# A change to a kernel

A Trainium2 kernel in raw Bass. Each change is traced through the code before it is run; then its result is given, and at the end why.

## The inputs

From the reference program:

~~~python
D_MODEL = 1024
BATCH = 1
SEQ = 512
DEPTH = 1
CHUNK = 64
EPS = 1e-6
GMLP_BLOCK = 128
GMLP_GROUPS = 4
GMLP_GROUP_DIM = 128
GMLP_WIDTH = GMLP_GROUPS * GMLP_GROUP_DIM
HG_HEADS = 8
HG_DK = 128
HG_DV = D_MODEL // HG_HEADS
HG_WIDTH = HG_HEADS * HG_DK
HG_VWIDTH = HG_HEADS * HG_DV
N_BRANCH = 2
D_FF = 4 * D_MODEL
IN_SPLITS = (GMLP_WIDTH, GMLP_WIDTH, HG_WIDTH, HG_WIDTH, HG_VWIDTH, HG_VWIDTH, D_MODEL, D_MODEL)
IN_COLS = sum(IN_SPLITS)
DEPTH_2 = 2
N_A = DEPTH_2 // 2
N_B = DEPTH_2 - N_A
N_HEADS = 16
HEAD_DIM = D_MODEL // N_HEADS
CONV_W = 3
D_FF_2 = 2816
Q_BLOCK = 128
_drawn_inputs = setup_inputs
def setup_inputs(seed=0):
    out = dict(first_inputs(seed))
    for name, value in second_inputs(seed + 1).items():
        if name != "x":
            out[name + "_2"] = value
    return out
def setup_inputs(seed=0):
    import zlib
    import numpy as np
    out = dict(_drawn_inputs(seed))
    spreads = {}
    factors = {'gmlp_ln_g': 3.265,
     'gmlp_ln_b': 8.0,
     'gmlp_bs': 2.757,
     'hg_norm_g': 2.942,
     'attn_norm_2': 3.383,
     'ffn_norm_2': 5.384,
     'kv_norm_2': 28.985,
     'k_norm_2': 31.997,
     'q_norm_2': 27.439}
    for name, (base, spread) in spreads.items():
        noise = np.random.default_rng([zlib.crc32(name.encode()), seed]).standard_normal(out[name].shape)
        drawn = base * np.exp(spread * noise) if base else spread * noise
        out[name] = __import__('jax').numpy.asarray(drawn.astype(out[name].dtype))
    for name, factor in factors.items():
        out[name] = (out[name] * factor).astype(out[name].dtype)
    return out
~~~

## The kernel

This version passes the check below. Parts that the changes do not touch are left out, as marked.

~~~python
from contextlib import ExitStack, contextmanager
import numpy as np
import concourse.bass as bass
from concourse import mybir
P = 128
SEQ = 512
D = 1024
DT = D // P
GROUPS = 4
HEADS_H = 8
D_FF1 = 4 * D
FF1_CHUNKS = D_FF1 // D
D_FF2 = 2816
FF2_TILES = D_FF2 // P
FF2_CHUNKS = (8, 8, 6)
HEADS_A = 16
HEAD_DIM = 64
EPS = 1e-6
BLK = SEQ // P
HALVES = (64, 32, 16, 8, 4, 2, 1)
LEVELS = len(HALVES)
NEG = -1e30
EXP_AND_LOG = 6
ARENA = 17328
RING = 3
FEED = 2
FILL = {0: [("zu", i) for i in range(4)], 8: [("gb", 6), ("gb", 7), ("upa", 0), ("upa", 1), ("upa", 2)]}
# ... lines 28 to 31 left out
ORDER = [("zv", i) for i in range(4)]
# ... lines 33 to 40 left out
AT = {key: i for i, key in enumerate(ORDER)}
START = {name: i for (name, n), i in AT.items() if n == 0}
N_PANELS = len(ORDER)
LEVEL_GROUPS = ((0, 1), (2, 3), (4, 5), (6,))
GROUPS_L = len(LEVEL_GROUPS)
CONST_COLS, LATE_COLS, PARAM_COLS = {}, {}, {}
# ... lines 47 to 51 left out
N_CONST = _at
LATE = _at = CONST_COLS["reset"][0]
# ... lines 54 to 56 left out
N_LATE = _at - LATE
# ... lines 58 to 64 left out
N_PARAM = _at
# ... lines 66 to 68 left out
HID_HEADS, HID_MIX, HID_FF1, HID_CONV, HID_FFN0, HID_ATTN, HID_FFN1 = 0, 8, 16, 48, 56, 78, 86
class Steps:
    def __init__(self, eng, sem):
        self.eng, self.sem, self.n = eng, sem, 0
    def done(self, ins):
        ins.then_inc(self.sem, 1)
        self.n += 1
        return ins
    def wait(self):
        self.eng.wait_ge(self.sem, self.n)
def build(nc, xT, panels, const, late, param, rows, ws, outT):
    F, R, BF = mybir.dt.float32, mybir.dt.float32r, mybir.dt.bfloat16
    ALU, AX = mybir.AluOpType, mybir.AxisListType
    ACT = mybir.ActivationFunctionType
    ctx = ExitStack()
    with ctx:
        def sb(name, shape, dt=F):
            return ctx.enter_context(nc.sbuf_tensor(name, shape, dt))
        def sem(name):
            return ctx.enter_context(nc.semaphore(name))
# ... lines 89 to 94 left out
        b_hi = sb("b_hi", [P, DT, SEQ], R)
        b_lo = sb("b_lo", [P, DT, SEQ], R)
        A, B = (a_hi, a_lo), (b_hi, b_lo)
# ... lines 98 to 104 left out
        def c(name):
            a, n = (CONST_COLS if name in CONST_COLS else LATE_COLS)[name]
            return consts[:, a:a + n]
        def gain(name, i=0):
            a, _ = PARAM_COLS[name]
            return params[:, a + i:a + i + 1]
        used = [0]
        def take(*shape):
            n = int(np.prod(shape))
            a = used[0]
            used[0] += n
            assert used[0] <= ARENA, used[0]
            v = arena[:, a:a + n]
            if len(shape) == 2:
                v = v.rearrange("p (a n) -> p a n", a=shape[0])
            return v
# ... lines 121 to 158 left out
        OFF_P = [0, 128, 384, 768]
        OFF_T = [0, 5 * P, 8 * P, 4 * P]
        q_raw, q_n, q_sq, o_all = take(SEQ), take(SEQ), take(SEQ), take(SEQ)
        q_inv = q_sq
        prob, prob_t = [take(1280) for _ in range(2)], take(2, 1280)
        row_neg, row_sum, row_inv = take(2 * BLK), take(2 * BLK), take(2 * BLK)
        logit, logit_a, log_c = (prob_t[:, 0, 0:SEQ], prob_t[:, 0, SEQ:2 * SEQ], prob_t[:, 1, 0:SEQ])
        gate, gate_l = squares, sum_sq
        forget = gm_hi[:, 0, :]
        ps = ctx.enter_context(nc.psum_tensor("ps", [P, 8, SEQ], F))
# ... lines 169 to 175 left out
        x_high, x_low = sem("x_high"), sem("x_low")
        hid_high, hid_low = sem("hid_high"), sem("hid_low")
        squared, summed = sem("squared"), sem("summed")
        sums_ready, sums_read, root_ready = sem("sums_ready"), sem("sums_read"), sem("root_ready")
# ... lines 180 to 193 left out
            "level_made", "level_taken", "kv_made", "states_done"))
        scores_clear = sem("scores_clear")
        spans_done, decays_done, queries_decayed = (sem(n) for n in ("spans_done", "decays_done", "queries_decayed"))
        o_made, o_squared, y_b, cum_done = sem("o_made"), sem("o_squared"), sem("y_b"), sem("cum_done")
        cum_keyed = sem("cum_keyed")
        relu_done, conv_done, silu_done, hid_raw = (sem(n) for n in (
            "relu_done", "conv_done", "silu_done", "hid_raw"))
        k_squared, k_normed, v_copied, v_spread = (sem(n) for n in (
            "k_squared", "k_normed", "v_copied", "v_spread"))
        l_abs, l_log, log_done, forget_high, forget_done = (sem(n) for n in (
            "l_abs", "l_log", "log_done", "forget_high", "forget_done"))
        scored, maxed, exped, scaled, turned_p, copied_even, copied_odd, attended, attn_read = (sem(n) for n in (
            "scored", "maxed", "exped", "scaled", "turned_p", "copied_even", "copied_odd", "attended", "attn_read"))
        q_squared, q_normed, gate_log, gate_arg, gate_done = (sem(n) for n in (
            "q_squared", "q_normed", "gate_log", "gate_arg", "gate_done"))
        def bank_of(p):
            return p if p < GROUPS else p % 2
        def even(buf):
            return buf.rearrange("p (j c n) -> p j c n", j=BLK // 2, c=2)[:, :, 0, :]
        def odd(buf):
            return buf.rearrange("p (j c n) -> p j c n", j=BLK // 2, c=2)[:, :, 1, :]
        def odd_back(buf):
            return buf.rearrange("p (j c n) -> p j c n", j=BLK // 2, c=2)[:, :, 1, ::-1]
        def halves_of(buf):
            return [buf[:, i * SEQ // 2:(i + 1) * SEQ // 2].rearrange("p (j n) -> p j n", j=BLK // 2) for i in (0, 1)]
        block = ctx.enter_context(nc.Block())
        S = START
        SCORES = {(0, 3): (2, 0), (0, 2): (3, 0), (0, 0): (3, 384), (0, 1): (4, 0),
                  (1, 3): (5, 0), (1, 2): (6, 0), (1, 0): (6, 384), (1, 1): (7, 0)}
        SCORE_ORDER = [(side, b) for b in (3, 2, 0, 1) for side in (0, 1)]
        SOFTMAX_ORDER = [(0, 3), (1, 3), (0, 2), (0, 0), (1, 2), (1, 0), (0, 1), (1, 1)]
        SCORES_BEFORE = (1, 2, 5, 5, 6, 6, 7, 8)
        MAXIMA_BEFORE = (1, 2, 4, 4, 6, 6, 7, 8)
        TURNED = [(2, [(0, 0, 0)]), (3, [(0, 3, 0), (0, 1, P)]), (5, [(1, 0, 0)]), (6, [(1, 3, 0), (1, 1, P)]),
                  (7, [(0, 2, 0), (1, 2, 2 * P)])]
        def half_of(side):
            return slice(side * HEAD_DIM, (side + 1) * HEAD_DIM)
        @block.sync
        def _(sp):
            def load(p):
                if p >= RING:
                    sp.wait_ge(w_low, p - RING + 1)
                sp.dma_start(w_raw[:, p % RING, :], panels[p]).then_inc(w_in[p % RING], 16)
            sp.dma_start(params[:], param).then_inc(param_in, 16)
            for m in range(DT):
                sp.dma_start(x[:, m, :], xT[m]).then_inc(x_in[m], 16)
                if m < 2:
                    load(m)
# ... lines 242 to 259 left out
        def _(pool):
            def low(p):
                if p >= N_PANELS:
                    return
                pool.wait_ge(w_high, p + 1)
                if p >= RING:
                    pool.wait_ge(made, p - RING + 1)
                nc.gpsimd.tensor_tensor(w_lo[:, p % RING, :], w_raw[:, p % RING, :], w_hi[:, p % RING, :].bitcast(F),
                                        ALU.subtract).then_inc(w_low, 1)
            for p in range(N_PANELS):
                low(p)
        @block.scalar
        def _(act):
            steps = Steps(act, act_steps)
            def high(p):
                if p >= N_PANELS:
                    return
                act.wait_ge(w_in[p % RING], 16 * (p // RING + 1))
                if p >= RING:
                    act.wait_ge(made, p - RING + 1)
                nc.scalar.copy(w_hi[:, p % RING, :], w_raw[:, p % RING, :]).then_inc(w_high, 1)
            def split(dst, src, scale=None):
                return nc.scalar.activation(dst, src, ACT.Copy, scale=1.0 if scale is None else scale)
            def load_exp_and_log():
                act.add_instruction(mybir.InstLoadActFuncSet(
                    name=nc.get_next_instruction_name(), act_func_set_id=EXP_AND_LOG, ins=[], outs=[]))
            def root(r, src, inv_n, dst):
                act.wait_ge(sums_ready, r + 1)
                nc.scalar.activation(dst, src, ACT.Ln, bias=c("eps"), scale=inv_n).then_inc(sums_read, 1)
                act.wait_ge(sums_read, r + 1)
                nc.scalar.activation(dst, dst, ACT.Exp, scale=-0.5).then_inc(root_ready, 1)
            def stream_root(r):
                load_exp_and_log()
                root(r, ps[:, 7, :], 1.0 / D, inv_rms[:, :])
            def log_sigmoid_part(dst, src, done):
                steps.done(nc.scalar.activation(dst, src, ACT.Abs))
                steps.wait()
                steps.done(nc.scalar.activation(dst, dst, ACT.Exp, scale=-1.0))
                steps.wait()
                nc.scalar.activation(dst, dst, ACT.Ln, bias=1.0).then_inc(done, 1)
            def square_x(s, m):
                if s > 0 or m >= 2:
                    act.wait_ge(summed, 8 * s + m - 1)
                nc.scalar.activation(squares[:, m % 2, :], x[:, m, :], ACT.Square).then_inc(squared, 1)
            def split_x(m, name, to):
                split(to[0][:, m, :], x[:, m, :], gain(name, m)).then_inc(x_high, 1)
# ... lines 306 to 316 left out
            def gelu(t, panel):
                act.wait_ge(evicted, AT[panel] + 1)
                nc.scalar.activation(t, t, ACT.Gelu).then_inc(gelu_done, 1)
# ... lines 320 to 326 left out
            def norm_gmlp():
                act.wait_ge(ln_var, BLK)
                steps.done(nc.scalar.activation(ln_root[:, :], ln_mv[:, :, 1], ACT.Ln, bias=c("eps")))
                steps.wait()
                nc.scalar.activation(ln_inv[:, :], ln_root[:, :], ACT.Exp, scale=-0.5).then_inc(ln_rooted, 1)
            def split_gmlp(groups):
                for gr in groups:
                    act.wait_ge(y_a, gr + 1)
                    split(gm_hi[:, gr, :], zu[:, gr, :]).then_inc(gm_high, 1)
            def head(h, a):
# ... lines 337 to 399 left out
                if a is not None:
                    act.wait_ge(y_b, a + 1)
                    split(b_hi[:, a, :], o_tmp[:, :]).then_inc(hid_high, 1)
                for e in range(1, len(fill)):
                    high(p + 6 + e)
# ... lines 405 to 414 left out
            for m in range(DT):
                act.wait_ge(y_mixed, m + 1)
                if m == 0:
                    act.wait_ge(made, AT["gb", 7] + 1)
                split(a_hi[:, m, :], y[:, m, :]).then_inc(hid_high, 1)
            def residual(p0, s, name, to):
                for m in range(DT):
                    high(p0 + m + FEED)
                    act.wait_ge(evicted, p0 + m + 1)
                    square_x(s, m)
                    split_x(m, name, to)
            residual(S["out1"], S_FFN, "norm_ffn", B)
            def ff1_up(ch):
                p0 = S["ff1"] + 16 * ch
                for m in range(DT):
                    high(p0 + m + FEED)
                    if ch == 0 and m == 0:
                        stream_root(R_FFN)
                    act.wait_ge(hid_raw, 8 * ch + (m + 1))
                    split(a_hi[:, m, :], relu_sq[:, m % 2, :]).then_inc(hid_high, 1)
            for ch in range(FF1_CHUNKS):
                ff1_up(ch)
# ... lines 437 to 459 left out
            for m in range(DT):
# ... lines 461 to 463 left out
                act.wait_ge(hid_raw, m + (8 * FF1_CHUNKS + 1))
                split(a_hi[:, m, :], conv_o[:, m % 2, :]).then_inc(hid_high, 1)
            residual(S["out2"], S_FFN0, "ffn_0", B)
            def ffn(l):
                base = S[f"ffn_{l}"]
                raw0 = 8 * FF1_CHUNKS + DT + l * FF2_TILES
                p0, t0 = base, 0
                for n, size in enumerate(FF2_CHUNKS):
                    for m in range(size):
                        p = p0 + 2 * m
                        high(p + FEED)
                        if n == 0 and m == 0:
                            stream_root(R_FFN1 if l else R_FFN0)
                        act.wait_ge(conv_done, m + (l * FF2_TILES + t0 + 1))
                        nc.scalar.activation(conv_u[:, m % 2, :], conv_u[:, m % 2, :],
                                             ACT.Silu).then_inc(silu_done, 1)
                        high(p + FEED + 1)
                        act.wait_ge(hid_raw, m + (raw0 + t0 + 1))
                        split((b_hi if l else a_hi)[:, m, :], conv_o[:, m % 2, :]).then_inc(hid_high, 1)
                    p0 += 2 * size
                    t0 += size
                    if n == len(FF2_CHUNKS) - 1 and l == 0:
                        residual(p0, S_ATTN1, "kv", B)
                    else:
                        for m in range(DT):
                            high(p0 + m + FEED)
                    p0 += DT
            ffn(0)
            def root_k(m):
                if m > 0:
                    act.wait_ge(k_normed, m)
                root(R_K + m, ps[:, 7, :], 1.0 / HEAD_DIM, k_inv[:, :])
            for m in range(DT):
                high(S["k"] + m + FEED)
                if m == 0:
                    stream_root(R_ATTN1)
# ... lines 500 to 503 left out
            for m in range(DT):
                high(S["v"] + m + FEED)
                if m == 0:
                    root_k(DT - 1)
# ... lines 508 to 511 left out
                split_x(m, "attn_1", A)
            high(S["f"] + FEED)
            act.wait_ge(l_abs, 1)
            steps.done(nc.scalar.activation(logit_a, logit_a, ACT.Exp, scale=-1.0))
            steps.wait()
            nc.scalar.activation(logit_a, logit_a, ACT.Ln, bias=1.0).then_inc(l_log, 1)
            def forget_rows():
                act.wait_ge(log_done, 1)
                split(forget, log_c).then_inc(forget_high, 1)
            def softmax(a):
                for (side, b), before in zip(SOFTMAX_ORDER, MAXIMA_BEFORE):
                    bk, at = SCORES[side, b]
                    act.wait_ge(maxed, a * 2 * BLK + before)
                    nc.scalar.activation(prob[side][:, OFF_P[b]:OFF_P[b] + P * (b + 1)], ps[:, bk, at:at + P * (b + 1)],
                                         ACT.Exp, bias=row_neg[:, side * BLK + b:side * BLK + b + 1],
                                         accum_out=row_sum[:, side * BLK + b:side * BLK + b + 1]).then_inc(exped, 1)
            def copy_prob(a):
                for side in range(2):
                    act.wait_ge(turned_p, a * len(TURNED) + 2 * side + 1)
                    nc.scalar.copy(prob_t[:, side, 0:SEQ], ps[:, 5 if side else 2, :]).then_inc(copied_even, 1)
                act.wait_ge(turned_p, a * len(TURNED) + 5)
                nc.scalar.copy(prob_t[:, :, OFF_T[2]:], ps[:, 7, :].rearrange("p (s n) -> p s n", s=2)).then_inc(copied_even, 1)
            def pair(m, a):
                p = S["qg"] + 2 * m if m is not None else None
                if m is not None:
                    high(p + FEED)
                if a is not None:
                    softmax(a)
                if m is not None:
                    act.wait_ge(evicted, p + 1)
                    nc.scalar.activation(q_sq[:, :], q_raw[:, :], ACT.Square).then_inc(q_squared, 1)
                    high(p + FEED + 1)
                    root(R_Q + m, ps[:, 4, :], 1.0 / HEAD_DIM, q_inv[:, :])
                if a is not None:
                    copy_prob(a)
                if m == 0:
                    forget_rows()
                if m is not None:
                    act.wait_ge(evicted, p + 2)
                    log_sigmoid_part(gate_l[:, :], gate[:, m % 2, :], gate_log)
                    act.wait_ge(gate_arg, m + 1)
                    nc.scalar.activation(gate[:, m % 2, :], gate_l[:, :], ACT.Exp).then_inc(gate_done, 1)
                if a is not None:
                    act.wait_ge(attn_read, a + 1)
                    split(b_hi[:, a, :], o_all[:, :]).then_inc(hid_high, 1)
            for m in range(DT):
                pair(m, m - 1 if m > 0 else None)
            high(S["out3"] + FEED)
            pair(None, DT - 1)
            for m in range(DT):
                if m > 0:
                    high(S["out3"] + m + FEED)
                act.wait_ge(evicted, S["out3"] + m + 1)
                square_x(S_FFN1, m)
                split_x(m, "ffn_1", A)
            ffn(1)
        @block.vector
        def _(dve):
            v = nc.vector
            steps = Steps(dve, dve_steps)
            def link(ins):
                steps.done(ins)
                steps.wait()
            def bank(p):
                return ps[:, bank_of(p), :]
            def wait_made(p):
                dve.wait_ge(made, p + 1)
            def scale_out(dst, p):
                wait_made(p)
                return v.tensor_tensor(dst, bank(p), inv_rms[:, :], ALU.mult)
            def wait_root(r):
                dve.wait_ge(root_ready, r + 1)
# ... lines 584 to 597 left out
            def low_x(n, m, name, to):
                dve.wait_ge(x_high, 8 * n + m + 1)
                v.scalar_tensor_tensor(to[1][:, m, :], x[:, m, :], gain(name, m), to[0][:, m, :].bitcast(F),
                                       ALU.mult, ALU.subtract).then_inc(x_low, 1)
            def low_hid(count, m, src, to):
                dve.wait_ge(hid_high, count)
                v.tensor_tensor(to[1][:, m, :], src, to[0][:, m, :].bitcast(F),
                                ALU.subtract).then_inc(hid_low, 1)
            def residual(p0, s, n, name, to):
                for m in range(DT):
                    wait_made(p0 + m)
                    if s == S_FFN:
                        dve.wait_ge(x_again[m], 16)
                    v.tensor_tensor(x[:, m, :], x[:, m, :], bank(p0 + m), ALU.add).then_inc(evicted, 1)
                    if s is not None:
                        sum_squares(s, m)
                    low_x(n, m, name, to)
# ... lines 615 to 626 left out
            def layer_norm(b):
                v.tensor_scalar(vn[:, b, :], ps[:, 2 + b, :], ln_mv[:, b, 0:1], ln_inv[:, b:b + 1],
                                ALU.subtract, ALU.mult).then_inc(v_normed, 1)
            def gmlp_bias():
                dve.wait_ge(ws_summed, 1)
                for gr in range(GROUPS):
                    at = slice(gr * P, (gr + 1) * P)
                    steps.done(v.scalar_tensor_tensor(mix_bias[:, at], ps[:, 7, at], gain("ln_b", gr), rows_sb[:, at],
                                                      ALU.mult, ALU.add))
                steps.wait()
            def gmlp_stats():
                for b in range(BLK):
                    dve.wait_ge(v_turned, b + 1)
                    link(v.bn_stats(ln_stats[:, b, :], ps[:, 2 + b, :]))
                    v.bn_aggr(ln_mv[:, b, :], ln_stats[:, b, :]).then_inc(ln_var, 1)
            def gmlp_out(gr):
                dve.wait_ge(mixed, gr + 1)
                bias = mix_bias[:, gr * P:(gr + 1) * P].unsqueeze(1).broadcast_to([P, BLK, P])
                v.scalar_tensor_tensor(zv[:, gr, :].rearrange("p (b n) -> p b n", b=BLK),
                                       ps[:, 2 + gr, :].rearrange("p (b n) -> p b n", b=BLK),
                                       gain("ln_g", gr), bias, ALU.mult, ALU.add).then_inc(mixed_read, 1)
            def gmlp_gate(gr):
                dve.wait_ge(mixed_read, gr + 1)
                dve.wait_ge(gelu_done, GROUPS + gr + 1)
                v.tensor_tensor(zu[:, gr, :], zu[:, gr, :], zv[:, gr, :], ALU.mult).then_inc(y_a, 1)
            def low_gmlp(gr):
                dve.wait_ge(gm_high, gr + 1)
                v.tensor_tensor(gm_lo[:, gr, :], zu[:, gr, :], gm_hi[:, gr, :].bitcast(F),
                                ALU.subtract).then_inc(gm_low, 1)
# ... lines 656 to 681 left out
            def states(a):
                dve.wait_ge(kv_made, a + 1)
                link(v.tensor_copy(state[:, 0, :], ps[:, 3, 0:P]))
                for n in range(1, BLK - 1):
                    ins = v.scalar_tensor_tensor(state[:, n, :], state[:, n - 1, :], chunk_decay[:, n:n + 1],
                                                 ps[:, 3, n * P:(n + 1) * P], ALU.mult, ALU.add)
                    if n < BLK - 2:
                        link(ins)
                ins.then_inc(states_done, 1)
            cum_k = g
            def key_order(buf, first, across, half, column=1):
                steps = [[across, 2], [2 * half, SEQ // (4 * half)], [column, half]]
                return bass.AP(buf.tensor, buf.offset + first, [buf.ap[0]] + steps)
            def turn_back():
                for i, part in enumerate((even, odd_back)):
                    v.tensor_copy(halves_of(cum_r)[i], part(cum))
                    ins = v.tensor_tensor(halves_of(cum_k)[i], part(cum), part(za), ALU.subtract)
                ins.then_inc(cum_keyed, 1)
# ... lines 700 to 712 left out
            def decay_queries(tiles):
                for n in tiles:
                    half = HALVES[n - 1]
                    lv = qk[:, 1 + n, SEQ // 2:SEQ].rearrange("p (s h) -> p s h", h=half)
                    qv = q[:, :].rearrange("p (b s h) -> p b s h", s=2, h=half)[:, :, 1, :]
                    v.tensor_tensor(lv, lv, qv, ALU.mult).then_inc(queries_decayed, 1)
            def fill_out(p):
                name, m = ORDER[p]
                if name == "upa":
                    wait_made(p)
                    dve.wait_ge(gate_a, m + 1)
                    v.tensor_tensor(y[:, m, :], y[:, m, :], bank(p), ALU.mult).then_inc(evicted, 1)
                else:
                    scale_out({"zu": zu, "ga": y, "gb": gb}[name][:, m, :], p).then_inc(evicted, 1)
# ... lines 727 to 846 left out
            def ff1_up(ch):
                p0 = S["ff1"] + 16 * ch
                for m in range(DT):
                    if ch == 0 and m == 0:
                        wait_root(R_FFN)
                    scale_out(relu[:, m % 2, :], p0 + m).then_inc(evicted, 1)
                    dve.wait_ge(evicted, p0 + (m + 1))
                    v.scalar_tensor_tensor(relu_sq[:, m % 2, :], relu[:, m % 2, :], 0.0, relu[:, m % 2, :],
                                           ALU.max, ALU.mult).then_inc(hid_raw, 1)
                    low_hid(8 * ch + (HID_FF1 + m + 1), m, relu_sq[:, m % 2, :], A)
# ... lines 857 to 886 left out
            def convolve(dst, src, taps):
                link(v.tensor_scalar(dst, src[:, 2:SEQ + 2], taps[2], None, ALU.mult))
                link(v.scalar_tensor_tensor(dst, src[:, 1:SEQ + 1], taps[1], dst, ALU.mult, ALU.add))
                return v.scalar_tensor_tensor(dst, src[:, 0:SEQ], taps[0], dst, ALU.mult, ALU.add)
# ... lines 891 to 901 left out
            def ffn(l):
                p0, t0 = S[f"ffn_{l}"], 0
                hid0 = HID_FFN1 if l else HID_FFN0
                v.memset(padded[:, :, 0:2], 0.0)
                wait_root(R_FFN1 if l else R_FFN0)
                for n, size in enumerate(FF2_CHUNKS):
                    for m in range(size):
                        p, j = p0 + 2 * m, m % 2
                        scale_out(padded[:, j, 2:SEQ + 2], p).then_inc(evicted, 1)
                        dve.wait_ge(evicted, p + 1)
                        convolve(conv_u[:, j, :], padded[:, j, :],
                                 [gain(f"conv_{l}", m + (t * FF2_TILES + t0)) for t in range(3)]).then_inc(conv_done, 1)
                        scale_out(conv_t[:, j, :], p + 1).then_inc(evicted, 1)
                        dve.wait_ge(evicted, p + 2)
                        dve.wait_ge(silu_done, m + (l * FF2_TILES + t0 + 1))
                        v.tensor_tensor(conv_o[:, j, :], conv_u[:, j, :], conv_t[:, j, :],
                                        ALU.mult).then_inc(hid_raw, 1)
                        low_hid(m + (hid0 + t0 + 1), m, conv_o[:, j, :], B if l else A)
                    p0 += 2 * size
                    t0 += size
                    last = n == len(FF2_CHUNKS) - 1
                    if last and l == 0:
                        residual(p0, S_ATTN1, X_KV, "kv", B)
                    else:
                        for m in range(DT):
                            wait_made(p0 + m)
                            v.tensor_tensor(x[:, m, :], x[:, m, :], bank(p0 + m), ALU.add).then_inc(evicted, 1)
                    p0 += DT
            ffn(0)
            wait_root(R_ATTN1)
            def norm_k(m):
                wait_root(R_K + m)
                v.scalar_tensor_tensor(k_all[:, m, :], k_raw[:, m % 2, :], gain("k_norm"), k_inv[:, :],
                                       ALU.mult, ALU.mult).then_inc(k_normed, 1)
# ... lines 936 to 953 left out
            dve.wait_ge(evicted, p + 1)
            link(v.tensor_scalar(logit, logit, gain("b_f"), None, ALU.add))
            v.scalar_tensor_tensor(logit_a, logit, -1.0, logit, ALU.mult, ALU.max).then_inc(l_abs, 1)
            v.tensor_scalar(q_gain[:, :], gain("q_norm"), HEAD_DIM ** -0.5, None, ALU.mult)
# ... lines 958 to 960 left out
            dve.wait_ge(l_log, 1)
            link(v.scalar_tensor_tensor(logit, logit, 0.0, logit_a, ALU.min, ALU.subtract))
            v.tensor_tensor_scan(log_c, c("ones")[:, 0:1].broadcast_to([P, SEQ]), logit, 0.0,
                                 ALU.mult, ALU.add).then_inc(log_done, 1)
            def forget_rows():
                dve.wait_ge(forget_high, 1)
                dve.wait_ge(log_done, 1)
                for r in (slice(32, 64), slice(96, 128)):
                    ins = v.tensor_tensor(forget[r, :], log_c[r, :], forget[r, :].bitcast(F), ALU.subtract)
                ins.then_inc(forget_done, 1)
            def maxima(a):
                for (side, b), before in zip(SOFTMAX_ORDER, SCORES_BEFORE):
                    bk, at = SCORES[side, b]
                    dve.wait_ge(scored, a * 2 * BLK + before)
                    v.tensor_reduce(row_neg[:, side * BLK + b:side * BLK + b + 1], ps[:, bk, at:at + P * (b + 1)],
                                    AX.X, ALU.max, negate=True).then_inc(maxed, 1)
            def scale_prob(a):
                dve.wait_ge(exped, a * 2 * BLK + 2 * BLK)
                link(v.reciprocal(row_inv[:, :], row_sum[:, :]))
                for side in range(2):
                    for b in range(BLK):
                        at = prob[side][:, OFF_P[b]:OFF_P[b] + P * (b + 1)]
                        v.tensor_scalar(at, at, row_inv[:, side * BLK + b:side * BLK + b + 1], None,
                                        ALU.mult).then_inc(scaled, 1)
            def copy_prob(a):
                for side in range(2):
                    dve.wait_ge(turned_p, a * len(TURNED) + 2 * side + 2)
                    v.tensor_copy(prob_t[:, side, SEQ:2 * SEQ], ps[:, 6 if side else 3, :]).then_inc(copied_odd, 1)
            def pair(m, a):
                p = S["qg"] + 2 * m if m is not None else None
                if a is not None:
                    maxima(a)
                    scale_prob(a)
                if m is not None:
                    scale_out(q_raw[:, :], p).then_inc(evicted, 1)
                if a is not None:
                    copy_prob(a)
                if m is not None:
                    wait_root(R_Q + m)
                    v.scalar_tensor_tensor(q_n[:, :], q_raw[:, :], q_gain[:, :], q_inv[:, :],
                                           ALU.mult, ALU.mult).then_inc(q_normed, 1)
                    if m == 0:
                        forget_rows()
                    scale_out(gate[:, m % 2, :], p + 1).then_inc(evicted, 1)
                if a is not None:
                    dve.wait_ge(gate_done, a + 1)
                    dve.wait_ge(attended, a + 1)
                    if a > 0:
                        dve.wait_ge(hid_high, HID_ATTN + a)
                    v.tensor_tensor(o_all[:, :], ps[:, 4, :], gate[:, a % 2, :], ALU.mult).then_inc(attn_read, 1)
                if m is not None:
                    dve.wait_ge(gate_log, m + 1)
                    v.scalar_tensor_tensor(gate_l[:, :], gate[:, m % 2, :], 0.0, gate_l[:, :], ALU.min,
                                           ALU.subtract).then_inc(gate_arg, 1)
                if a is not None:
                    low_hid(a + (HID_ATTN + 1), a, o_all[:, :], B)
            for m in range(DT):
                pair(m, m - 1 if m > 0 else None)
            pair(None, DT - 1)
            residual(S["out3"], S_FFN1, X_FFN1, "ffn_1", A)
            ffn(1)
        @block.tensor
        def _(pe):
            def product(p, hi, lo, tiles=DT, ready=None, done=None, part=None):
                j = p % RING
                part = part or (0, tiles)
                if part[0] == 0:
                    pe.wait_ge(w_low, p + 1)
                    if p >= GROUPS:
                        pe.wait_ge(evicted, p - 1)
                for kt in range(*part):
                    if ready is not None:
                        pe.wait_ge(ready, done + (kt + 1))
                    wh, wl = w_hi[:, j, kt * P:(kt + 1) * P], w_lo[:, j, kt * P:(kt + 1) * P]
                    o = ps[:, bank_of(p), :]
                    nc.tensor.matmul(o, wh, hi[:, kt, :], start=(kt == 0), stop=False)
                    nc.tensor.matmul(o, wh, lo[:, kt, :], start=False, stop=False)
                    ins = nc.tensor.matmul(o, wl, hi[:, kt, :], start=False, stop=(kt == tiles - 1))
                if part[1] == tiles:
                    ins.then_inc(made, 1)
            def sums(bank_n, weights, src):
                nc.tensor.matmul(ps[:, bank_n, :], weights, src, start=True, stop=True).then_inc(sums_ready, 1)
            def stream_sums(s):
                if s == S_MIX:
                    pe.wait_ge(c_in, 16)
                pe.wait_ge(summed, 8 * s + 8)
                sums(7, c("ones"), sum_sq[:, :])
            def linear(p0, n, hi, lo, ready, done, tiles=DT, stream=None):
                for m in range(n):
                    product(p0 + m, hi, lo, tiles, ready if m == 0 else None, done)
                    if m == 0 and stream is not None:
                        stream_sums(stream)
            def first_pair():
                def part(p, kt, w, src, start=False, stop=False):
                    return nc.tensor.matmul(ps[:, p, :], w[:, p, kt * P:(kt + 1) * P], src[:, kt, :],
                                            start=start, stop=stop)
                for kt in range(DT + 2):
                    if kt < DT:
                        pe.wait_ge(x_high, kt + 1)
                        for p in range(2):
                            pe.wait_ge(w_high, p + 1)
                            part(p, kt, w_hi, a_hi, start=(kt == 0))
                    if kt >= 2:
                        pe.wait_ge(x_low, kt - 1)
                        for p in range(2):
                            part(p, kt - 2, w_hi, a_lo)
                for p in range(2):
                    pe.wait_ge(w_low, p + 1)
                    for kt in range(DT):
                        ins = part(p, kt, w_lo, a_hi, stop=(kt == DT - 1))
                    ins.then_inc(made, 1)
            pe.wait_ge(scores_clear, 1)
            for n in range(5):
                nc.tensor.matmul(ps[:, 7, :], scores[:, 0, :], scores[:, :, :], start=True, stop=True)
            first_pair()
            product(2, a_hi, a_lo)
            stream_sums(S_MIX)
            product(3, a_hi, a_lo)
            def turn_zv(b):
                pe.wait_ge(gelu_done, GROUPS)
                for gr in range(GROUPS):
                    ins = nc.tensor.transpose(ps[:, 2 + b, gr * P:(gr + 1) * P],
                                              zv[:, gr, b * P:(b + 1) * P], c("ident"))
                ins.then_inc(v_turned, 1)
            def mix():
                pe.wait_ge(v_normed, BLK)
                for gr in range(GROUPS):
                    for b in range(BLK):
                        ins = nc.tensor.matmul(ps[:, 2 + gr, b * P:(b + 1) * P], vn[:, b, gr * P:(gr + 1) * P],
                                               ws_sb[:, gr, :], start=True, stop=True)
                    ins.then_inc(mixed, 1)
            def turns(a):
# ... lines 1093 to 1095 left out
                else:
                    pe.wait_ge(mixed_read, GROUPS)
                for b in range(BLK):
                    ins = nc.tensor.transpose(ps[:, 2, b * P:(b + 1) * P], vT[:, b * P:(b + 1) * P], c("ident"))
# ... lines 1100 to 1128 left out
            def chunk_kv(a):
                pe.wait_ge(copied_v, a + 1)
                pe.wait_ge(copied_k, a + 1)
                for b in range(BLK - 1):
                    ins = nc.tensor.matmul(ps[:, 3, b * P:(b + 1) * P], k_nat[:, b, :], v_nat[:, b, :],
                                           start=True, stop=True)
                ins.then_inc(kv_made, 1)
            def outputs(a):
                if a > 0:
                    pe.wait_ge(y_b, a)
                pe.wait_ge(states_done, a + 1)
                pe.wait_ge(queries_decayed, a * (LEVELS + 1) + (LEVELS + 1))
                pe.wait_ge(level_taken, a * GROUPS_L + GROUPS_L)
                for b in range(BLK):
                    at = slice(b * P, (b + 1) * P)
                    ins = nc.tensor.matmul(ps[:, 7, at], v_nat[:, b, :], scores[:, b, :], start=True, stop=(b == 0))
                    if b > 0:
                        ins = nc.tensor.matmul(ps[:, 7, at], state[:, b - 1, :], qk[:, 1, at], start=False, stop=True)
                ins.then_inc(o_made, 1)
            def output_sums(a):
                pe.wait_ge(o_squared, a + 1)
                sums(2, c("ones"), o_sq[:, :])
            def up_a(m):
                product(S["upa"] + m, gm_hi, gm_lo, GROUPS, gm_low if m == 0 else None, 0)
# ... lines 1153 to 1220 left out
            def ffn(l):
                p0, t0 = S[f"ffn_{l}"], 0
                norm, hid = (A, B) if l else (B, A)
                for n, size in enumerate(FF2_CHUNKS):
                    linear(p0, 2 * size, *norm, x_low if n == 0 else None, 8 * (X_FFN1 if l else X_FFN0),
                           stream=(S_FFN1 if l else S_FFN0) if n == 0 else None)
                    p0 += 2 * size
                    linear(p0, DT, *hid, hid_low, (HID_FFN1 if l else HID_FFN0) + t0, tiles=size)
                    p0 += DT
                    t0 += size
            ffn(0)
            pe.wait_ge(late_in, 16)
            def k_sums(m):
                pe.wait_ge(k_squared, m + 1)
                pe.wait_ge(sums_read, R_K + m)
                sums(7, c("halves"), k_sq[:, m % 2, :])
            def spread_v(m):
                pe.wait_ge(evicted, S["v"] + m + 1)
                if m >= 2:
                    pe.wait_ge(v_copied, m - 1)
                for b in range(BLK):
                    ins = nc.tensor.transpose(ps[:, 2 + m % 2, b * P:(b + 1) * P],
                                              v_raw[:, m % 2, b * P:(b + 1) * P], c("ident"))
                ins.then_inc(v_spread, 1)
# ... lines 1245 to 1261 left out
            def score_heads(a):
                pe.wait_ge(q_normed, a + 1)
                for b in (3, 2, 0, 1):
                    if a > 0 and b == 1:
                        pe.wait_ge(attn_read, a)
                    for side in range(2):
                        bk, at = SCORES[side, b]
                        nc.tensor.matmul(ps[:, bk, at:at + P * (b + 1)], q_n[half_of(side), b * P:(b + 1) * P],
                                         k_all[half_of(side), a, 0:P * (b + 1)], start=True, stop=False)
                    for side in range(2):
                        bk, at = SCORES[side, b]
                        hot = (2 * a + side) * P
                        nc.tensor.matmul(ps[:, bk, at:at + P * (b + 1)],
                                         gm_lo[half_of(side), hot // SEQ, hot % SEQ:hot % SEQ + P],
                                         forget[half_of(side), 0:P * (b + 1)], start=False, stop=False)
                    for n in range(2):
                        part = slice((1 - n) * HEAD_DIM, (1 - n) * HEAD_DIM + P)
                        for side in range(2):
                            bk, at = SCORES[side, b]
                            ins = nc.tensor.matmul(ps[:, bk, at + b * P:at + (b + 1) * P], mask_q[half_of(side), part],
                                                   mask_k[half_of(side), part], start=False, stop=(n == 1))
                            if n == 1:
                                ins.then_inc(scored, 1)
            def turn_prob(a):
                pe.wait_ge(scaled, a * 2 * BLK + 2 * BLK)
                for bk, parts in TURNED:
                    for side, b, at in parts:
                        for qb in range(b, BLK):
                            off, to = OFF_P[qb] + b * P, at + (qb - b) * P
                            ins = nc.tensor.transpose(ps[:, bk, to:to + P], prob[side][:, off:off + P], c("ident"))
                    ins.then_inc(turned_p, 1)
            def attend(a):
                pe.wait_ge(copied_even, a * 3 + 3)
                pe.wait_ge(copied_odd, a * 2 + 2)
                for b in range(BLK):
                    for side in range(2):
                        f = b * P + side * HEAD_DIM
                        ins = nc.tensor.matmul(ps[half_of(side), 4, b * P:SEQ], v_all[:, a, f:f + HEAD_DIM],
                                               prob_t[:, side, OFF_T[b]:OFF_T[b] + SEQ - P * b],
                                               start=(b == 0), stop=(b == BLK - 1))
                ins.then_inc(attended, 1)
            def pair(m, a):
                p = S["qg"] + 2 * m if m is not None else None
                if a is not None:
                    score_heads(a)
                if m is not None:
                    product(p, a_hi, a_lo, DT, x_low if m == 0 else None, 8 * X_Q)
                    product(p + 1, a_hi, a_lo, part=(0, 4))
                    if a is not None:
                        pe.wait_ge(exped, a * 2 * BLK + 2 * BLK)
                    pe.wait_ge(q_squared, m + 1)
                    sums(4, c("halves"), q_sq[:, :])
                else:
                    product(S["out3"], b_hi, b_lo, DT, hid_low, HID_ATTN, part=(0, 7))
                    product(S["out3"] + 1, b_hi, b_lo, part=(0, 3))
                if a is not None:
                    turn_prob(a)
                if m is not None:
                    product(p + 1, a_hi, a_lo, part=(4, DT))
                else:
                    product(S["out3"] + 1, b_hi, b_lo, part=(3, 7))
                if a is not None:
                    if m is not None:
                        pe.wait_ge(sums_read, m + (R_Q + 1))
                    attend(a)
            pair(0, None)
            pe.wait_ge(forget_done, 1)
            for m in range(1, DT):
                pair(m, m - 1)
            pair(None, DT - 1)
            product(S["out3"], b_hi, b_lo, DT, hid_low, HID_ATTN, part=(7, DT))
            product(S["out3"] + 1, b_hi, b_lo, part=(7, DT))
            linear(S["out3"] + 2, DT - 2, b_hi, b_lo, None, None)
            ffn(1)
def constants():
    t = np.arange(P)
    levels = np.zeros((P, LEVELS, 2, P // 2), np.uint8)
    for n, half in enumerate(HALVES):
        later = t[t % (2 * half) >= half]
        same = t[:, None] // (2 * half) == later[None, :] // (2 * half)
        levels[:, n, 0] = same & (t[:, None] % (2 * half) < half)
        levels[:, n, 1] = levels[::-1, n, 0]
    diagonal = np.stack([np.eye(P), np.eye(P)[::-1]], axis=1).astype(np.uint8)
    reset = np.tile((np.arange(SEQ) % P != 0).astype(np.float32), (P, 1))
    def packed(a):
        return np.ascontiguousarray(a.reshape(P, -1)).view(np.float32)
    def bf16(a):
        return packed((np.ascontiguousarray(a, np.float32).view(np.uint32) >> 16).astype(np.uint16))
    band = np.arange(3 * HEAD_DIM)[None, :] - HEAD_DIM - t[:, None] % HEAD_DIM
    parts = {"ident": np.eye(P), "ones": np.ones((P, P)), "eps": np.full((P, 1), EPS), "reset": reset,
             "levels": packed(levels), "diagonal": packed(diagonal)}
    late = {"halves": (t[:, None] // HEAD_DIM == t[None, :] // HEAD_DIM),
            "mask_q": bf16(band == 0), "mask_k": bf16(np.where(band > 0, NEG, 0.0)),
            "onehot": -np.tile(np.eye(P // 4)[:, :HEADS_A], (4, 1))}
    return [np.concatenate([np.asarray(of[n], np.float32) for n in names], axis=1)
            for of, names in ((parts, CONST_COLS), (late, LATE_COLS))]
def by_panel(w):
    rows, cols = w.shape
    out = np.zeros((cols // P, P, DT, P), w.dtype)
    out[:, :, :rows // P] = w.reshape(rows // P, P, cols // P, P).transpose(2, 1, 0, 3)
    return out.reshape(cols // P, P, D)
def lay_out(i):
    w_in = i["w_in"][0]
    g = GROUPS * P
    zu, zv, zq, zf, zi, zo, ga, gb = (by_panel(w) for w in np.split(w_in, np.cumsum(
        [g, g, D, D, D, D, D]).tolist(), axis=1))
# ... lines 1368 to 1374 left out
    def ffn(l):
        a, gg = (by_panel(w) for w in np.split(i["ffn_w_up_2"][l], 2, axis=1))
        out, t = [], 0
        for size in FF2_CHUNKS:
            out.append(np.stack([a[t:t + size], gg[t:t + size]], axis=1).reshape(-1, P, D))
            out.append(by_panel(i["ffn_w_down_2"][l][t * P:(t + size) * P]))
            t += size
        return np.concatenate(out)
# ... lines 1383 to 1396 left out
    def cols(a):
        return a.reshape(-1, P).T
    parts = {"norm_mix": cols(i["norm_mix"][0]), "norm_ffn": cols(i["norm_ffn"][0]),
# ... lines 1400 to 1402 left out
             "hg_norm": i["hg_norm_g"][0][:, None], "k_norm": np.tile(i["k_norm_2"], 2)[:, None],
             "q_norm": np.tile(i["q_norm_2"][0], 2)[:, None], "b_f": b_f,
# ... lines 1405 to 1413 left out
def kernel(**inputs):
# ... lines 1415 to 1418 left out
    for name, a in lay_out({n: np.asarray(a) for n, a in inputs.items()}).items():
        a = np.ascontiguousarray(a)
        arrays[f"in_{name}"] = a
        args.append(nc.dram_tensor(f"in_{name}", a.shape, mybir.dt.from_np(a.dtype), kind="ExternalInput").ap())
    out = nc.dram_tensor("outT", (DT, P, SEQ), mybir.dt.float32, kind="ExternalOutput").ap()
# ... lines 1424 to 1427 left out
~~~

## The check

Each version is built for the chip and then run in the instruction-level simulator with its race detector on. The run must end, and the outputs must be finite and agree with the reference within bounds. A version can fail by a data race, a semaphore race, a deadlock, NaN or inf, wrong values, a read of memory that it has not written, or a refusal by the build. The simulator fills memory that was never written with NaN and refuses most reads of bytes that still belong to an earlier tile.

## Change 1, to the kernel above

~~~diff
--- before.py
+++ after.py
@@ -206,7 +206,10 @@
             "scored", "maxed", "exped", "scaled", "turned_p", "copied_even", "copied_odd", "attended", "attn_read"))
         q_squared, q_normed, gate_log, gate_arg, gate_done = (sem(n) for n in (
             "q_squared", "q_normed", "gate_log", "gate_arg", "gate_done"))
+        S = START
         def bank_of(p):
+            if p == S["out3"] + 2:
+                return 6
             return p if p < GROUPS else p % 2
         def even(buf):
             return buf.rearrange("p (j c n) -> p j c n", j=BLK // 2, c=2)[:, :, 0, :]
@@ -217,13 +220,12 @@
         def halves_of(buf):
             return [buf[:, i * SEQ // 2:(i + 1) * SEQ // 2].rearrange("p (j n) -> p j n", j=BLK // 2) for i in (0, 1)]
         block = ctx.enter_context(nc.Block())
-        S = START
         SCORES = {(0, 3): (2, 0), (0, 2): (3, 0), (0, 0): (3, 384), (0, 1): (4, 0),
                   (1, 3): (5, 0), (1, 2): (6, 0), (1, 0): (6, 384), (1, 1): (7, 0)}
         SCORE_ORDER = [(side, b) for b in (3, 2, 0, 1) for side in (0, 1)]
-        SOFTMAX_ORDER = [(0, 3), (1, 3), (0, 2), (0, 0), (1, 2), (1, 0), (0, 1), (1, 1)]
-        SCORES_BEFORE = (1, 2, 5, 5, 6, 6, 7, 8)
-        MAXIMA_BEFORE = (1, 2, 4, 4, 6, 6, 7, 8)
+        SOFTMAX_ORDER = [(side, b) for side in (0, 1) for b in (3, 2, 0, 1)]
+        SCORES_BEFORE = (1, 5, 5, 7, 7, 7, 7, 8)
+        MAXIMA_BEFORE = (1, 3, 3, 4, 5, 7, 7, 8)
         TURNED = [(2, [(0, 0, 0)]), (3, [(0, 3, 0), (0, 1, P)]), (5, [(1, 0, 0)]), (6, [(1, 3, 0), (1, 1, P)]),
                   (7, [(0, 2, 0), (1, 2, 2 * P)])]
         def half_of(side):
@@ -533,11 +535,10 @@
                 nc.scalar.copy(prob_t[:, :, OFF_T[2]:], ps[:, 7, :].rearrange("p (s n) -> p s n", s=2)).then_inc(copied_even, 1)
             def pair(m, a):
                 p = S["qg"] + 2 * m if m is not None else None
+                if a is not None:
+                    softmax(a)
                 if m is not None:
                     high(p + FEED)
-                if a is not None:
-                    softmax(a)
-                if m is not None:
                     act.wait_ge(evicted, p + 1)
                     nc.scalar.activation(q_sq[:, :], q_raw[:, :], ACT.Square).then_inc(q_squared, 1)
                     high(p + FEED + 1)
@@ -974,14 +975,14 @@
                     dve.wait_ge(scored, a * 2 * BLK + before)
                     v.tensor_reduce(row_neg[:, side * BLK + b:side * BLK + b + 1], ps[:, bk, at:at + P * (b + 1)],
                                     AX.X, ALU.max, negate=True).then_inc(maxed, 1)
-            def scale_prob(a):
-                dve.wait_ge(exped, a * 2 * BLK + 2 * BLK)
-                link(v.reciprocal(row_inv[:, :], row_sum[:, :]))
-                for side in range(2):
-                    for b in range(BLK):
-                        at = prob[side][:, OFF_P[b]:OFF_P[b] + P * (b + 1)]
-                        v.tensor_scalar(at, at, row_inv[:, side * BLK + b:side * BLK + b + 1], None,
-                                        ALU.mult).then_inc(scaled, 1)
+            def scale_prob(a, side):
+                dve.wait_ge(exped, a * 2 * BLK + (side + 1) * BLK)
+                of = slice(side * BLK, (side + 1) * BLK)
+                link(v.reciprocal(row_inv[:, of], row_sum[:, of]))
+                for b in range(BLK):
+                    at = prob[side][:, OFF_P[b]:OFF_P[b] + P * (b + 1)]
+                    v.tensor_scalar(at, at, row_inv[:, side * BLK + b:side * BLK + b + 1], None,
+                                    ALU.mult).then_inc(scaled, 1)
             def copy_prob(a):
                 for side in range(2):
                     dve.wait_ge(turned_p, a * len(TURNED) + 2 * side + 2)
@@ -990,10 +991,13 @@
                 p = S["qg"] + 2 * m if m is not None else None
                 if a is not None:
                     maxima(a)
-                    scale_prob(a)
+                    if a > 0:
+                        low_hid(a + HID_ATTN, a - 1, o_all[:, :], B)
+                    scale_prob(a, 0)
                 if m is not None:
                     scale_out(q_raw[:, :], p).then_inc(evicted, 1)
                 if a is not None:
+                    scale_prob(a, 1)
                     copy_prob(a)
                 if m is not None:
                     wait_root(R_Q + m)
@@ -1005,14 +1009,12 @@
                 if a is not None:
                     dve.wait_ge(gate_done, a + 1)
                     dve.wait_ge(attended, a + 1)
-                    if a > 0:
-                        dve.wait_ge(hid_high, HID_ATTN + a)
                     v.tensor_tensor(o_all[:, :], ps[:, 4, :], gate[:, a % 2, :], ALU.mult).then_inc(attn_read, 1)
                 if m is not None:
                     dve.wait_ge(gate_log, m + 1)
                     v.scalar_tensor_tensor(gate_l[:, :], gate[:, m % 2, :], 0.0, gate_l[:, :], ALU.min,
                                            ALU.subtract).then_inc(gate_arg, 1)
-                if a is not None:
+                if m is None:
                     low_hid(a + (HID_ATTN + 1), a, o_all[:, :], B)
             for m in range(DT):
                 pair(m, m - 1 if m > 0 else None)
@@ -1313,17 +1315,21 @@
                     sums(4, c("halves"), q_sq[:, :])
                 else:
                     product(S["out3"], b_hi, b_lo, DT, hid_low, HID_ATTN, part=(0, 7))
-                    product(S["out3"] + 1, b_hi, b_lo, part=(0, 3))
+                    product(S["out3"] + 1, b_hi, b_lo, part=(0, 6))
                 if a is not None:
                     turn_prob(a)
                 if m is not None:
                     product(p + 1, a_hi, a_lo, part=(4, DT))
                 else:
-                    product(S["out3"] + 1, b_hi, b_lo, part=(3, 7))
+                    product(S["out3"] + 1, b_hi, b_lo, part=(6, 7))
+                    pe.wait_ge(copied_odd, a * 2 + 2)
+                    product(S["out3"] + 2, b_hi, b_lo, part=(0, 3))
                 if a is not None:
                     if m is not None:
                         pe.wait_ge(sums_read, m + (R_Q + 1))
                     attend(a)
+                if m is None:
+                    product(S["out3"] + 2, b_hi, b_lo, part=(3, 7))
             pair(0, None)
             pe.wait_ge(forget_done, 1)
             for m in range(1, DT):
@@ -1331,7 +1337,8 @@
             pair(None, DT - 1)
             product(S["out3"], b_hi, b_lo, DT, hid_low, HID_ATTN, part=(7, DT))
             product(S["out3"] + 1, b_hi, b_lo, part=(7, DT))
-            linear(S["out3"] + 2, DT - 2, b_hi, b_lo, None, None)
+            product(S["out3"] + 2, b_hi, b_lo, part=(7, DT))
+            linear(S["out3"] + 3, DT - 3, b_hi, b_lo, None, None)
             ffn(1)
 def constants():
     t = np.arange(P)
~~~

### Trace

1. The diff, hunk by hunk.
- `S = START` moves above `bank_of`; `bank_of` returns 6 for panel `S["out3"] + 2`.
- `SOFTMAX_ORDER` becomes side by side; `SCORES_BEFORE` and `MAXIMA_BEFORE` get new counts (semaphores `scored`, `maxed`; banks 2 to 7).
- Scalar `pair`: `softmax(a)` runs before `high(p + FEED)`.
- Vector `scale_prob(a, side)`: one side per call, on slices of `row_inv` and `row_sum`, waiting on `exped`.
- Vector `pair`: `low_hid` for head a-1 moves behind `maxima(a)`; the explicit wait on `hid_high` goes; the last `low_hid` runs only when `m is None`.
- Tensor `pair`: with `m is None`, out3+1 is split (0,6), (6,7), and out3+2 is started as (0,3), (3,7) around `attend`, after a wait on `copied_odd`.
- Tensor tail: out3+2 ends with (7,DT), and `linear` starts at out3+3.

2. Score counts. `score_heads` increments `scored` for b in (3,2,0,1), side 0 then side 1: (0,3)=1, (1,3)=2, (0,2)=3, (1,2)=4, (0,0)=5, (1,0)=6, (0,1)=7, (1,1)=8. Does each maximum wait until its whole bank is written? (0,3), bank 2: 1. (0,2) and (0,0), bank 3: 5, the later of 3 and 5. (0,1), bank 4: 7. (1,3), bank 5: 7, which covers 2. (1,2) and (1,0), bank 6: 7, which covers 6. (1,1), bank 7: 8. `SCORES_BEFORE` is right.

3. Maximum counts. The Trainium skill's PSUM page says two engines in one bank and quadrant collide, reads against reads included. In the new order the maxima are numbered 1 to 8. Bank 3 is read by numbers 2 and 3, so softmax of (0,2) and (0,0) must wait for 3: the tuple has 3, 3. Bank 6 is numbers 6 and 7, and the tuple has 7, 7. The others are 1, 4, 5, 8. This closes.

4. Scalar `softmax` before `high(p + FEED)`. Could the weights for the current panels be held back? Product p of pair m uses `high(p)`, issued in pair m-1 as that pair's `high(p + FEED)`, and product p+1 uses its `high(p + FEED + 1)`. Scores need only `q_normed` and, for b == 1, `attn_read`, both from earlier pairs. Nothing in `softmax` needs panel p+2. No cycle here.

5. `scale_prob` by side. For side 0 the wait is a*8+4; the first four `exped` increments come from side 0 in the new order, so `row_sum[:, 0:4]` and `prob[0]` are complete. For side 1 the wait is a*8+8. The reciprocal of columns 4 to 7 goes through `link`, which waits before the scalings read it. The 8 `scaled` increments per head are still what `turn_prob` asks. Between the two calls `scale_out(q_raw...)` waits for `made` p+1; the tensor engine issues product p right after `score_heads` and needs nothing from `scale_prob(a, 1)`. This closes.

6. `low_hid` moved. For pair a, `low_hid(a + HID_ATTN, a - 1, ...)` waits for `hid_high` 86+a. The scalar engine raised that after `split(b_hi[:, a-1, :], o_all)`, which the later overwrite of `o_all` also needs; so the removed wait is covered by the one inside `low_hid`, earlier on the same queue. The low part itself reads `o_all` before that queue's later write, and the wait in `link(v.reciprocal(...))` of `scale_prob`, which stands between the two, covers that read. Head 7 is handled when `m is None`, so `hid_low` still gets eight increments. In pair(None, 7), `product(S["out3"], ..., part=(0, 7))` needs `hid_low` up to 86+7, and head 6 is now produced after `maxima(7)`, which depends only on the scores already issued. No cycle.

7. Bank 6 for out3+2. Is it free? `TURNED` writes bank 6 with side 1, and `copy_prob` on the vector engine reads bank 6 for side 1 as the second `copied_odd` increment. The added `pe.wait_ge(copied_odd, a * 2 + 2)` waits for it. The softmax reads of bank 6 precede `scaled`. `residual` reads through `bank(p)`, hence bank 6 as well. The bank choice holds.

8. Weights for out3+2. The scalar engine issues `high(S["out3"] + FEED)` before `pair(None, DT - 1)`; it waits for `made` out3, met by pair 7's last product. The pool's `low` waits for the same count. Therefore `w_low` out3+3 is reachable.

9. The other entry wait of `product`. With `part[0] == 0` the code runs `if p >= GROUPS: pe.wait_ge(evicted, p - 1)`. For p = out3+2 this asks `evicted` >= out3+1. What does that count mean? Each panel's eviction adds one, and the consumers read it so: `act.wait_ge(evicted, S["out3"] + m + 1)` for panel out3+m, `act.wait_ge(evicted, p + 1)` for q. Thus out3+1 means panel out3 itself has been evicted. For comparison, product(out3+1) asks for out3, which is pair 7's gate panel out3-1, evicted by `scale_out(gate[:, m % 2, :], p + 1)` in pair(7, 6); that one is reachable.

10. Can panel out3 be evicted at this point? Its eviction is in `residual(S["out3"], ...)` on the vector engine, behind `pair(None, DT - 1)`, and it starts with `wait_made(p0 + m)`, `made` >= out3+1. That increment is on `if part[1] == tiles: ins.then_inc(made, 1)`, which for out3 is the call `product(S["out3"], ..., part=(7, DT))`. That call stands after `pair(None, DT - 1)` on the tensor queue, behind the blocked wait.

11. The other side of the cycle. The vector engine in pair(None, 7) finishes `copy_prob` and then stands at `dve.wait_ge(attended, a + 1)` with a = 7, asking 8. `attend(7)` is issued after `product(S["out3"] + 2, ..., part=(0, 3))`. So the tensor engine waits for an eviction that needs both its own later matmul and the vector engine's progress, which needs `attend`. The rerouting of out3+2 to bank 6 removed the need for bank 0 to be empty, but the wait in `product` was left at p-1. Could an extra increment of `evicted` fill the gap? The count is matched to panels exactly by the waits in step 9, and the vector engine issues none in pair(None, 7) before the stop.

12. The tail. `linear(S["out3"] + 3, DT - 3, ...)` would ask `evicted` out3+2 after out3 and out3+1 are made, which is fine, but is never reached.

13. Weighing. Counts, bank orders and the delayed low part close. The early start of panel out3+2 meets a wait that only later instructions of the same queue can satisfy, on every schedule. The forecast is a hang in the last attention pair, with no earlier fault found in the changed lines.

Verdict before the run: it deadlocks (chance of passing: 3 in 100).

### Result

The version deadlocked.

~~~text
DeadlockException: Deadlock detected!
simulate(): machine quiescent with 30 timeline(s) still parked — deadlock:
  core 0 I-15606: parked on SemWait { wait: SyncWait { sync_type: semaphore, id: 106, ant_name: Some("evicted"), wait_mode: sem_ge_imm, wait_value: Some(278), wait_reg: None }, receive_overhead_ns: 29 }
  core 0 I-1641: parked on SemWait { wait: SyncWait { sync_type: semaphore, id: 103, ant_name: Some("w_high"), wait_mode: sem_ge_imm, wait_value: Some(281), wait_reg: None }, receive_overhead_ns: 8 }
  core 0 I-3926: parked on SemWait { wait: SyncWait { sync_type: semaphore, id: 208, ant_name: Some("attn_read"), wait_mode: sem_ge_imm, wait_value: Some(8), wait_reg: None }, receive_overhead_ns: 8 }
[cut]
~~~

## Trying a fix

Steps 9 to 11 found it. I-15606 is parked on `evicted` 278, likely out3+1; `attn_read` 8 (I-1641's successor line) is head 7, behind `attend(7)`. The message is cut. Panel out3+2 must drop the bank-reuse wait; bank 6 is cleared by `copied_odd`.

~~~diff
--- before.py
+++ after.py
@@ -1029,5 +1029,5 @@
                 if part[0] == 0:
                     pe.wait_ge(w_low, p + 1)
-                    if p >= GROUPS:
+                    if p >= GROUPS and p != S["out3"] + 2:
                         pe.wait_ge(evicted, p - 1)
                 for kt in range(*part):
~~~

Panel out3+2 starts once `w_low` and `copied_odd` allow, so `attend(7)` is reached and both evictions follow. Bank 6 has its last earlier reader in `copy_prob`, and out3+3 still waits for `evicted` out3+2, out3+4 for out3+3. The risk is a race that the deadlock hid, in the split softmax, the moved `low_hid` or the new accumulation; the printed waits cover each, so it weighs little. Chance of passing: 90 in 100.

The patched version passed the check.

The run confirms that panel out3+2 needs no eviction count once it has waited for `copied_odd`; the patched version was not run on a chip. The patch cures the cycle and gives up no part of the change. "must drop" is too strong: asking `evicted` >= p-2 for this panel, met by panel out3-1, would also do. Reading 278 as out3+1 was a guess at left-out lines, marked "likely".

## Why change 1 failed

The deciding rule is in the code: a wait cannot be met by instructions behind it on its own queue. Before the change the same wait was safe, because `linear(S["out3"] + 2, ...)` came after panel out3's last part and after `attend(7)`. The cycle is in the semaphores themselves, so by the code a chip would hang too; not run.

The trace in hindsight. The trace's forecast was right, and by the true cause; steps 9 to 11 decided it. The message's `w_high` 281 fits the pool's wait for panel out3+3, which gives out3 = 277.

Step 6 has a wrong number. "waits for `hid_high` 86+a" should be 78+a, since HID_ATTN is 78 and 86 is HID_FFN1; likewise "needs `hid_low` up to 86+7" should be 78+7, that is 85. Its conclusion is untouched by this. Step 11 names the wrong bank: out3+2 is then panel 279, and `p % 2` would put it in bank 1, the bank of panel out3, not bank 0. The cycle is the same either way.

The patched version keeps the score counts, the side order, the late `low_hid` and bank 6, and passes the check with them, so steps 2 to 7 met no contradiction there. No run tested these hunks alone. The panel order is in left-out lines; steps 8 and 9 take panel out3-1 to be pair 7's gate panel, which the printed `high` calls, made panel by panel, bear out.

To carry over. When a panel's product is started earlier, whether or not it also moves to another PSUM bank, check each entry wait of the shared helper for that panel: find the instruction that raises the awaited count and see that it does not depend on work queued behind the wait.
